# A change to a kernel

A Trainium2 kernel in raw Bass. Each change is traced through the code before it is run; then its result is given, and at the end why.

## The inputs

From the reference program:

~~~python
D_MODEL = 1024
BATCH = 1
SEQ = 256
DEPTH = 4
CHUNK = 64
N_MIXERS = 3
N_A = (DEPTH + 2) // 3
N_B = (DEPTH + 1) // 3
N_C = DEPTH // 3
D_FF = 2816
EPS = 1e-6
NEG_INF = -1e30
HEADS_A = 16
HEAD_DIM_A = D_MODEL // HEADS_A
LEFT_CHUNKS = 8
BAND = (LEFT_CHUNKS + 1) * CHUNK
REL_CLIP = 128
GMLP_CHUNK = 128
D_GATE = D_MODEL
GMLP_GROUPS = 8
GMLP_GROUP_DIM = D_GATE // GMLP_GROUPS
HEADS_C = 8
HEAD_DIM_C = D_MODEL // (2 * HEADS_C)
Q_BLOCK = 128
DEPTH_2 = 2
MEM_LEN = 256
NEG_INF_2 = -1e30
FORCE_SCORE = 1e4
CONV_CH = 512
CONV_WIDTH = 31
NSA_HEADS = 8
NSA_KV_GROUPS = 2
NSA_HEAD_DIM = 64
CMP_BLOCK = 32
CMP_STRIDE = 16
CMP_HIDDEN = 256
SLC_BLOCK = 64
N_SELECT = 16
WINDOW = 512
NSA_QBLOCK = 64
MLA_HEADS = 4
Q_RANK = 384
KV_RANK = 256
QK_NOPE = 128
QK_ROPE = 64
V_DIM = 128
ROPE_THETA = 10000.0
ATTN_QBLOCK = 128
REL_BUCKETS = 32
REL_MAX_DIST = 128
XATTN_HEADS = 4
XATTN_HEAD_DIM = 128
FFN_HIDDEN = -(-8 * D_MODEL // (3 * 256)) * 256
_drawn_inputs = setup_inputs
def setup_inputs(seed=0):
    out = dict(first_inputs(seed))
    for name, value in second_inputs(seed + 1).items():
        if name != "x":
            out[name + "_2"] = value
    return out
def setup_inputs(seed=0):
    import zlib
    import numpy as np
    out = dict(_drawn_inputs(seed))
    spreads = {}
    factors = {'b_ln_g': 3.661,
     'b_ln_b': 3.528,
     'rel_bias_2': 8.0,
     'norm_mix_2': 8.0,
     'norm_xattn_2': 8.0,
     'norm_mem_2': 8.0,
     'norm_ffn_2': 6.562,
     'norm_final_2': 2.704,
     'conv_b_2': 7.538,
     'conv_ln_g_2': 8.0,
     'conv_ln_b_2': 8.0,
     'cmp_pos_k_2': 8.0,
     'cmp_w1_k_2': 4.474,
     'cmp_b1_k_2': 8.0,
     'cmp_w2_k_2': 4.443,
     'cmp_b1_v_2': 8.0,
     'mla_norm_q_2': 8.0,
     'mla_norm_kv_2': 8.0}
    for name, (base, spread) in spreads.items():
        noise = np.random.default_rng([zlib.crc32(name.encode()), seed]).standard_normal(out[name].shape)
        drawn = base * np.exp(spread * noise) if base else spread * noise
        out[name] = jnp.asarray(drawn.astype(out[name].dtype))
    for name, factor in factors.items():
        out[name] = (out[name] * factor).astype(out[name].dtype)
    return out
~~~

## The kernel

This version passes the check below. Parts that the changes do not touch are left out, as marked.

~~~python
import math
from contextlib import ExitStack
import concourse.bass as bass
from concourse import mybir
F32 = mybir.dt.float32
F32R = mybir.dt.float32r
I32 = mybir.dt.int32
ALU = mybir.AluOpType
ACT = mybir.ActivationFunctionType
AX = mybir.AxisListType
P = 128
S = 256
NT = S // P
D = 1024
KD = D // P
# ... lines 16 to 19 left out
EPS = 1e-6
# ... lines 21 to 23 left out
DH = 64
# ... lines 25 to 31 left out
CMP_BLOCK = 32
CMP_STRIDE = 16
CMP_HIDDEN = 256
N_CMP = (S - CMP_BLOCK) // CMP_STRIDE + 1
# ... lines 36 to 45 left out
COL_MERGE = 3032
N_REST = COL_MERGE - COL_REST
R_GATE, R_CQ, R_CKV, R_KPE = 0, 24, 408, 664
TW = 257
SLOTS = 3
# ... lines 51 to 54 left out
    def __init__(self, sem, reached, step=1):
        self.sem, self.reached, self.step, self.count = sem, reached, step, 0
    def next(self, key):
        self.count += self.step
        self.reached[key] = self.count
        return self.step
    def at(self, key):
        return self.reached.get(key, 1)
    def has(self, key):
        return key in self.reached
class Banks:
    def __init__(self, tiles, taken, readers):
        self.tiles, self.taken, self.readers, self.n, self.owner = tiles, taken, readers, 0, {}
    def take(self, pe, key):
        i = self.n % len(self.tiles)
        self.n += 1
        if i in self.owner:
            for reader in self.readers:
                if reader.has(self.owner[i]):
                    pe.wait_ge(reader.sem, reader.at(self.owner[i]))
        self.owner[i] = key
        self.taken[key] = i
        return self.tiles[i]
    def of(self, key):
        return self.tiles[self.taken.get(key, 0)]
# ... lines 80 to 91 left out
def weight_chunks(w):
    out = []
    def cols(key, m, c0, n, each=256):
        for h, c in enumerate(range(c0, c0 + n, each)):
            nn = min(each, c0 + n - c)
            out.append(((*key, h), [(lambda s, n=nn, k=m.shape[0] // P: s[:, 0:k * n].rearrange("p (k n) -> p k n", k=k),
                                     m[:, c:c + nn].rearrange("(k p) n -> p k n", p=P))]))
    def rows(key, m, nk):
        n, total = m.shape[1], m.shape[0] // P
        for h, k0 in enumerate(range(0, total, nk)):
            out.append(((*key, h), [(lambda s, n=n, nk=min(nk, total - k0): s[:, 0:nk * n].rearrange("p (k n) -> p k n", k=nk),
                                     m[k0 * P:min(k0 + nk, total) * P, :].rearrange("(k p) n -> p k n", p=P))]))
# ... lines 104 to 117 left out
    for l in range(DEPTH2):
        w_in = w["w_in_2"][l]
        L = ("l2", l)
        for c in range(2):
            cols((*L, "glu", c), w_in, c * 512, 512)
        for h in range(2):
            out.append(((*L, "q", h), [
                (lambda s, c=c, g=g: s[:, :].rearrange("p (k c g d) -> p k c g d", k=KD, c=2, g=2)[:, :, c, g, :],
                 w_in[:, COL_Q + (4 * g + 2 * h + c) * DH:COL_Q + (4 * g + 2 * h + c + 1) * DH].rearrange("(k p) d -> p k d", p=P))
# ... lines 127 to 140 stand in the diff
        for c in range(2):
            cols((*L, "out", c), w["w_out_2"][l], c * 512, 512)
        cols((*L, "xq"), w["w_xq_2"][l], 0, 512)
        cols((*L, "xk"), w["w_xkv_2"][l], 0, 512)
        cols((*L, "xv"), w["w_xkv_2"][l], 512, 512)
# ... lines 146 to 151 stand in the diff
    whole = [len(key) > 2 and key[2] == "cmp" for key, _ in chunks]
    split_no = [n - sum(whole[:n]) for n in range(len(chunks))]
    with ExitStack() as ctx:
        def sb(name, shape, dt=F32):
            return ctx.enter_context(nc.sbuf_tensor("sb_" + name, shape, dt))
        def signal(name, step=1):
# ... lines 158 to 162 left out
        hT = Split(sb("hT_high", [P, KD, S], F32R), sb("hT_low", [P, KD, S], F32R))
        oT = Split(sb("oT_high", [P, KD, S], F32R), sb("oT_low", [P, KD, S], F32R))
        xn = sb("xn", [P, NT, D])
        gain_row = [sb(f"gain_row{i}", [P, D]) for i in range(2)]
        o_rows = sb("o_rows", [P, NT, D])
# ... lines 168 to 176 left out
        ssum = sb("ssum", [P, 8])
        mean_sq = sb("mean_sq", [P, 16])
        rstd = sb("rstd", [P, 16])
        stats = sb("stats", [P, 2, 6])
        moments = sb("moments", [P, NT, 2])
        tmp = sb("tmp", [P, 512])
# ... lines 183 to 191 left out
        junk = prT[:, :, :].rearrange("p a s -> p (a s)")
        diag = sc[:, :, :].rearrange("p a s -> p (a s)")[:, 0:4 * P].rearrange("p (n m) -> p n m", n=4)
        rtmp = o_rows[:, 0, :].rearrange("p (n m) -> p n m", n=4)
# ... lines 195 to 222 left out
        u_rows = part(NT * D, "p (t n) -> p t n", t=NT)
        g_rows = part(NT * D, "p (t n) -> p t n", t=NT)
        ws = part(GROUPS_B * P, "p (g s) -> p g s", g=GROUPS_B)
        wsT = part(GROUPS_B * P, "p (g s) -> p g s", g=GROUPS_B)
# ... lines 227 to 232 stand in the diff
        vwin = part(NT * P, "p (t n) -> p t n", t=NT)
        qsT = part(4 * S, "p (c s) -> p c s", c=4)
        kslcT = part(S)
        kwinT = part(S)
        vslc = part(NT * P, "p (t n) -> p t n", t=NT)
        hid_c = part(2 * 2 * 30, "p (v f n) -> p v f n", v=2, f=2)
        kcT = part(32)
        vc = part(2 * DH, "p (g d) -> p g d", g=2)
# ... lines 241 to 262 left out
        blk = flat[:, 4 * S:4 * S + 960].rearrange("p (v j g c) -> p v j g c", v=2, j=16, g=2)
# ... lines 264 to 271 left out
        small_loaded = signal("small_loaded", 16)
# ... lines 273 to 275 left out
        act_read = signal("act_read")
        dve_read = signal("dve_read")
        squared = signal("squared")
# ... lines 279 to 287 left out
        mean_ready = signal("mean_ready")
        rstd_ready = signal("rstd_ready")
        x_ready = signal("x_ready")
        rows_ready = signal("rows_ready")
# ... lines 292 to 295 left out
        G = Banks(psum[0:4], plan.setdefault("bank_g", {}), readers)
        SB = Banks(psum[4:6], plan.setdefault("bank_s", {}), readers)
        TB = Banks(psum[6:8], plan.setdefault("bank_t", {}), readers)
        chunk_end = plan.setdefault("chunk_end", {})
# ... lines 300 to 329 left out
        def gcol(key, k=0):
            t, r = col[key]
            return gT[:, t, r + k:r + k + 1]
# ... lines 333 to 363 left out
        def raw_view(key):
            n = chunk_index[key]
            return chunks[n][1][0][0](slots[n % SLOTS])
# ... lines 367 to 424 left out
        def settle(eng, ins, sig, key=None):
# ... lines 426 to 430 left out
        def units_of(st):
# ... lines 432 to 448 left out
            elif kind == "l2":
                for t in range(NT):
                    for br in range(3):
                        for h in range(NSA_HEADS):
                            g = h // 4
                            half = slice(DH * g, DH * g + DH)
                            q = qsT[half, h % 4, t * P:(t + 1) * P]
                            if br == 0:
# ... lines 457 to 459 left out
                                bias = relN[:, h, top:top - CMP_STRIDE * (kn - 1) - 1:-CMP_STRIDE]
                                v = [vc[0:kn, g, :]]
                            else:
                                kn = P * (t + 1)
                                k = (kslcT if br == 1 else kwinT)[half, 0:kn]
                                bias = rev(relN[:, h, :], t, kn)
# ... lines 466 to 469 left out
            elif kind == "mla":
                for t in range(NT):
                    for h in range(MLA_HEADS):
                        half = slice(DH * (h % 2), DH * (h % 2) + DH)
# ... lines 474 to 493 left out
        def _(pe):
            def arrived(key):
                n = chunk_index[key]
                if whole[n]:
                    pe.wait_ge(slot_loaded[n % SLOTS].sem, slot_loaded[n % SLOTS].at(key))
                else:
                    pe.wait_ge(low_ready.sem, low_ready.at(n))
            def mm(o, lhsT, rhs, start, stop):
                return nc.tensor.matmul(o, lhsT, rhs, start=start, stop=stop)
# ... lines 503 to 507 left out
            def product(key, pairs, width, rows=P, c0=0, bank=None, done=True):
                o = (G.take(pe, key) if bank is None else bank)[0:rows, c0:c0 + width]
                for n, (lhsT, rhs) in enumerate(pairs):
                    if awaited and n % 2 == 0:
                        pe.wait_ge(dve_read.sem, dve_read.at(awaited.pop(0)))
                    one = split_mm if type(lhsT) is Split else mm
                    ins = one(o, lhsT, rhs, n == 0, n == len(pairs) - 1)
                if done:
                    ins.then_inc(matmul_done.sem, matmul_done.next(key))
            def to_columns(key, one, nk, ready=None, nt=NT):
                banks = []
                for t in range(nt):
                    if ready:
                        pe.wait_ge(rows_ready.sem, rows_ready.at(ready(t)))
                    for b in range((nk + 1) // 2):
                        if t == 0:
                            banks.append(G.take(pe, (key, b)))
                        for kt in range(2 * b, min(2 * b + 2, nk)):
                            ins = one(banks[b][:, (kt % 2) * S + t * P:(kt % 2) * S + (t + 1) * P], t, kt)
                        if t == nt - 1:
                            ins.then_inc(transposed.sem, transposed.next((key, b)))
            def turned(src):
                return lambda o, t, kt: nc.tensor.transpose(o, src(t, kt), ident[:, :])
# ... lines 531 to 534 left out
            def columns_gemm(ckeys, key, src):
                c = 0
                for ckey in ckeys:
                    arrived(ckey)
                    s = view(ckey)
                    for h in range(s.high.shape[2] // P):
                        chunk_of[(key, c)] = ckey
# ... lines 542 to 552 stand in the diff
                    for t in range(NT):
                        last_one = ckey == ckeys[-1]
                        ekey = (key, t) if last_one else (key, "part", t)
                        product(ekey, [(src[:, k, t * P:(t + 1) * P], s[:, k, :]) for k in range(KD)], n, c0=c0, bank=banks[t],
                                done=last_one or t == NT - 1)
                        chunk_end[ckey] = ekey
                    c0 += n
            def output_gemm(st, ckeys, src):
                banks = [[(SB, TB)[t].take(pe, ((st, "y", c), t)) for c in range(2)] for t in range(NT)]
# ... lines 562 to 565 left out
                for t in range(NT):
                    for h, ckey in enumerate(ckeys[2:]):
                        s = view(ckey)
                        product(((st, "y", 1), t), [(src[:, k, t * P:(t + 1) * P], s[:, k, :]) for k in range(KD)], 256,
                                c0=h * 256, bank=banks[t][1], done=h == 1)
            def wide_gemm(st, ckeys, key, src, between=None):
                final = key[1] == "y"
                while awaited:
                    pe.wait_ge(dve_read.sem, dve_read.at(awaited.pop(0)))
                banks = [[((SB, TB)[t] if final else G).take(pe, (key, t, h)) for h in range(2)] for t in range(NT)]
# ... lines 576 to 585 left out
                for n in range(together):
# ... lines 587 to 593 left out
                    ins.then_inc(matmul_done.sem, matmul_done.next((key, "chunk", ckeys[n])))
# ... lines 595 to 605 left out
            def ffn(st):
                norm((st, "norm"), x, 0)
                for j in range(KF // 2):
                    banks = [G.take(pe, (st, "h", 2 * j + c)) for c in range(2)]
                    for u, kind in enumerate(("gate", "up")):
                        ckey = (st, kind, j, 0)
                        arrived(ckey)
                        s = view(ckey)
                        for c in range(2):
                            key = (st, "h", 2 * j + c) if u else (st, "gate", j)
                            product(key, [(s[:, k, c * P:(c + 1) * P], hT[:, k, :]) for k in range(KD)], S,
                                    c0=u * S, bank=banks[c], done=bool(u or c))
                            chunk_end[ckey] = key
                wide_gemm(st[0], [(st, "out", m) for m in range(KF // 2)], (st, "y"), hidT, set_up if st == stages[0] else None)
            def attention(st):
                units = units_of(st)
                banks = {}
# ... lines 623 to 648 left out
            def mixer(st):
                i = st[1]
                norm((st, "norm"), x, 0)
                if i % 3 == 1:
# ... lines 653 to 659 left out
                    for t in range(NT):
                        pe.wait_ge(rows_ready.sem, rows_ready.at((st, "v", t)))
# ... lines 662 to 667 left out
                else:
# ... lines 669 to 672 left out
                    pe.wait_ge(act_read.sem, act_read.at(((st, "qk", 3), 2)))
                    pe.wait_ge(dve_read.sem, dve_read.at(((st, "qk", 3), 3)))
                    pe.wait_ge(dve_read.sem, dve_read.at(((st, "v", 1), 1)))
                    pe.wait_ge(act_read.sem, act_read.at(((st, "v", 1), 0)))
# ... lines 677 to 679 left out
            def branches(st):
# ... lines 681 to 686 left out
                for h, names in enumerate((("tok", 0), ("tok", 1), "kslc", "vslc", "kwin", "vwin")):
                    ckey = (*L, "kv", h // 2)
                    arrived(ckey)
                    s = view(ckey)[:, :, (h % 2) * P:(h % 2 + 1) * P]
                    if names in ("vslc", "vwin"):
# ... lines 692 to 694 left out
                        chunk_end[ckey] = ((st, names), 1)
                    else:
                        chunk_of[(st, names)] = ckey
                        product((st, names), [(s[:, k, :], hT[:, k, :]) for k in range(KD)], S)
# ... lines 699 to 717 stand in the diff
                            product((st, "vc", g), [(hid_c[:, 1, f, g * N_CMP:(g + 1) * N_CMP], w2v[:, f, :]) for f in range(2)],
                                    DH, rows=N_CMP)
                pe.wait_ge(dve_step.sem, dve_step.at((st, "conv")))
# ... lines 721 to 727 left out
                wide_gemm("conv", [(*L, "conv", h) for h in range(2)], (st, "yconv"), oT)
                pe.wait_ge(dve_read.sem, dve_read.at((st, "vc", 1)))
                pe.wait_ge(act_read.sem, act_read.at((st, "kwin")))
# ... lines 731 to 739 stand in the diff
                    s = view((*L, "uq", h))
                    for g in range(2):
                        product((st, "qn", 2 * h + g), [(s[:, k, g * 192:g * 192 + P], hT[:, k, :]) for k in range(3)], S)
# ... lines 743 to 761 left out
                pe.wait_ge(act_read.sem, act_read.at((st, "kn", 3)))
# ... lines 763 to 768 left out
            def memory(st):
# ... lines 770 to 775 left out
                pe.wait_ge(act_read.sem, act_read.at(((st, "xk"), 2)))
                pe.wait_ge(dve_read.sem, dve_read.at(((st, "xk"), 3)))
                pe.wait_ge(dve_read.sem, dve_read.at(((st, "xv"), 1)))
                pe.wait_ge(act_read.sem, act_read.at(((st, "xv"), 0)))
# ... lines 780 to 804 left out
        def _(act):
            def copy(o, i, scale=1.0):
                return nc.scalar.activation(o, i, ACT.Copy, scale=scale)
            def row_gain(n):
                if n >= 2:
                    act.wait_ge(dve_read.sem, dve_read.at(("gain", row_gains[n - 2][0])))
                if n < len(row_gains):
                    key, src = row_gains[n]
# ... lines 813 to 815 left out
            def ahead(key, by=AHEAD):
                while split_to[0] <= min(chunk_index[key] + by, last_chunk):
                    n = split_to[0]
                    split_to[0] += 1
                    if whole[n]:
                        continue
                    act.wait_ge(slot_loaded[n % SLOTS].sem, slot_loaded[n % SLOTS].at(chunks[n][0]))
                    m = users(n)
                    if m is not None:
                        act.wait_ge(matmul_done.sem, matmul_done.at(chunk_end.get(chunks[m][0])))
                    i = split_no[n] % SLOTS
                    nc.scalar.activation(high[i][:, 0:filled(n)], slots[n % SLOTS][:, 0:filled(n)], ACT.Copy) \
                        .then_inc(high_ready.sem, high_ready.next(n))
            def squares_free():
                if squared.count:
                    act.wait_ge(squared.sem, squared.count)
# ... lines 832 to 878 left out
            def attention(st):
                units = units_of(st)
                for i in range(len(units) + 1):
                    if i < len(units):
# ... lines 883 to 886 left out
                        nc.scalar.activation(pr[:, i % 3, 0:u["kn"]], sc[:, i % 3, 0:u["kn"]], ACT.Exp, bias=nmax[:, i % 3:i % 3 + 1],
                                             accum_out=sums[:, u["t"], u["col"]:u["col"] + 1]) \
# ... lines 889 to 942 left out
            def branches(st):
# ... lines 944 to 948 left out
                src = w["cmp_w2_k_2"][l].rearrange("(f p) d -> p f d", p=P)
                for dst, src in ((w2k[:, :, 0, :], src), (w2k[:, :, 1, :], src),
                                 (w2v, w["cmp_w2_v_2"][l].rearrange("(f p) d -> p f d", p=P))):
                    act.dma_start(dst, src).then_inc(small_loaded.sem, small_loaded.next(st))
                pre(st, ("norm_mix_2", l))
                for j in (0, 2):
                    ahead((*L, "glu", 0, j // 2))
                    act.wait_ge(matmul_done.sem, matmul_done.at(((st, "glu", 0), j)))
                    copy(aT[:, j, :], G.of(((st, "glu", 0), j))[:, 0:S]).then_inc(act_read.sem, act_read.next(((st, "glu", 0), j)))
                for j in range(4):
                    ahead((*L, "glu", 1, j // 2))
                    act.wait_ge(matmul_done.sem, matmul_done.at(((st, "glu", 1), j)))
                    nc.scalar.activation(bT[:, j, :], G.of(((st, "glu", 1), j))[:, 0:S], ACT.Sigmoid) \
                        .then_inc(act_read.sem, act_read.next(((st, "glu", 1), j)))
                for j in (0, 2):
                    ahead((*L, "q", j // 2))
                    act.wait_ge(matmul_done.sem, matmul_done.at(((st, "q"), j)))
                    copy(qsT[:, j, :], G.of(((st, "q"), j))[:, 0:S]).then_inc(act_read.sem, act_read.next(((st, "q"), j)))
                for h, name, dst in ((0, ("tok", 0), tokT[:, 0, :]), (1, "kslc", kslcT), (2, "kwin", kwinT)):
                    ahead((*L, "kv", h))
                    act.wait_ge(matmul_done.sem, matmul_done.at((st, name)))
                    copy(dst, G.of((st, name))[:, 0:S]).then_inc(act_read.sem, act_read.next((st, name)))
# ... lines 971 to 977 left out
                for h in range(3):
                    ahead((*L, "rest", h))
                for t in range(NT):
# ... lines 981 to 1000 stand in the diff
                    bank = G.of(((st, "convT"), b))
                    for kt in (2 * b, 2 * b + 1):
                        ins = nc.scalar.activation(convT[:, kt, :], bank[:, (kt % 2) * S:(kt % 2 + 1) * S], ACT.Silu,
                                                   scale=gcol(("conv_ln_g_2", l), kt), bias=gcol(("conv_ln_b_2", l), kt))
                    ins.then_inc(act_read.sem, act_read.next(((st, "convT"), b)))
                    act.wait_ge(act_read.sem, act_read.at(((st, "convT"), b)))
                    copy(oT.high[:, 2 * b:2 * b + 2, :], convT[:, 2 * b:2 * b + 2, :]) \
                        .then_inc(act_step.sem, act_step.next(((st, "convT"), b)))
                for h in range(2):
                    ahead((*L, "conv", h))
                attention(st)
# ... lines 1012 to 1031 stand in the diff
                    ahead((*L, "uq", h // 2))
                    act.wait_ge(matmul_done.sem, matmul_done.at((st, "qn", h)))
                    copy(qnT[:, h, :], G.of((st, "qn", h))[:, 0:S]).then_inc(act_read.sem, act_read.next((st, "qn", h)))
                ahead((*L, "ukv", 0))
                for h in range(MLA_HEADS):
                    act.wait_ge(matmul_done.sem, matmul_done.at((st, "kn", h)))
                    copy(knT[:, h, :], G.of((st, "kn", h))[:, 0:S]).then_inc(act_read.sem, act_read.next((st, "kn", h)))
                act.wait_ge(transposed.sem, transposed.at(((st, "peT"), 0)))
                copy(qpT[:, :, :].rearrange("p h s -> p (h s)"), G.of(((st, "peT"), 0))[:, :]) \
                    .then_inc(act_read.sem, act_read.next(((st, "peT"), 0)))
# ... lines 1042 to 1049 left out
            def memory(st):
# ... lines 1051 to 1061 left out
                for j in (0, 2):
                    ahead((*L, "xq", j // 2))
                    act.wait_ge(matmul_done.sem, matmul_done.at(((st, "xq"), j)))
                    copy(xqT[:, j, :], G.of(((st, "xq"), j))[:, 0:S]).then_inc(act_read.sem, act_read.next(((st, "xq"), j)))
                columns((st, "mem"), lambda k: gcol(("norm_mem_2", l), k), lambda k: oT[:, k, :])
                for j in (0, 2):
                    ahead((*L, "xk", j // 2))
                    act.wait_ge(matmul_done.sem, matmul_done.at(((st, "xk"), j)))
                    copy(xkT[:, j, :], G.of(((st, "xk"), j))[:, 0:S]).then_inc(act_read.sem, act_read.next(((st, "xk"), j)))
# ... lines 1071 to 1115 left out
        def _(pool):
            def step(ins, key=None):
                settle(pool, ins, pool_step, key)
            def power(key, c0, n):
                pool.wait_ge(mean_ready.sem, mean_ready.at(key))
                pool.tensor_tensor(rstd[:, c0:c0 + n], mean_sq[:, c0:c0 + n], minus_half[:, 0:n], ALU.pow) \
                    .then_inc(rstd_ready.sem, rstd_ready.next(key))
# ... lines 1123 to 1138 left out
            for st in stages:
# ... lines 1140 to 1151 left out
                if kind == "l2":
                    step(pool.memset(causal, 0.0))
                    step(pool.affine_select(out=causal, in_=causal, compare_op=ALU.is_ge, fill=NEG, base=-P,
                                            pattern=[[1, TW]], channel_multiplier=1))
# ... lines 1156 to 1163 stand in the diff
                        power(((st, "mem"), t), 2 + t, 1)
                for t in range(NT):
                    if st in gain_for:
                        power((st, "post", t), t, 1)
# ... lines 1168 to 1170 left out
        def _(dve):
            V = nc.vector
            def step(ins, key=None):
                settle(dve, ins, dve_step, key)
            split_to = [0]
            def ahead(key, by=AHEAD):
                while split_to[0] <= min(chunk_index[key] + by, last_chunk):
                    n = split_to[0]
                    split_to[0] += 1
                    if whole[n]:
                        continue
                    dve.wait_ge(high_ready.sem, high_ready.at(n))
                    i, size = split_no[n] % SLOTS, filled(n)
                    V.tensor_tensor(low[i][:, 0:size], slots[n % SLOTS][:, 0:size], high[i][:, 0:size].bitcast(F32), ALU.subtract) \
                        .then_inc(low_ready.sem, low_ready.next(n))
            def tick(sig, key):
                dve.sem_inc(sig.sem, sig.next(key))
            def mean(key, c0, n, src, count):
                V.tensor_scalar(mean_sq[:, c0:c0 + n], src, 1.0 / count, EPS, ALU.mult, ALU.add) \
                    .then_inc(mean_ready.sem, mean_ready.next(key))
            def mean_of_halves(n, t, c, s0, key, factor=1.0):
                f2 = factor ** 2
                dve.wait_ge(squared.sem, squared.at((n, t, 0)))
                step(V.tensor_scalar(mean_sq[:, c:c + 1], ssum[:, s0:s0 + 1], 1.0 / (D * f2), EPS / f2, ALU.mult, ALU.add))
                dve.wait_ge(squared.sem, squared.at((n, t, 1)))
                V.scalar_tensor_tensor(mean_sq[:, c:c + 1], ssum[:, s0 + 1:s0 + 2], 1.0 / (D * f2), mean_sq[:, c:c + 1],
                                       ALU.mult, ALU.add).then_inc(mean_ready.sem, mean_ready.next(key))
            def row_factor(n, t, d0=0):
                mean_of_halves(n, t, 2 + t, 4 + 2 * t, (n, t))
                dve.wait_ge(rstd_ready.sem, rstd_ready.at((n, t)))
                V.tensor_scalar(diag[:, d0 + t, :], ident[:, :], rstd[:, 2 + t:3 + t], None, ALU.mult) \
                    .then_inc(rows_ready.sem, rows_ready.next((n, t)))
            def turn(st):
                factor = 1.0 if st[0] == "mix" else 0.5
                gkey = gain_for.get(st)
                for t in range(NT):
                    if gkey:
# ... lines 1208 to 1210 left out
                        for h in range(2):
                            half = slice(h * 512, (h + 1) * 512)
# ... lines 1213 to 1216 left out
                    for h in range(2):
                        half = slice(h * 512, (h + 1) * 512)
# ... lines 1219 to 1238 left out
            def columns(n, gain, dst, nk=KD):
                for b in range((nk + 1) // 2):
                    dve.wait_ge(act_step.sem, act_step.at((n, b)))
                    bank = G.of((n, b))
                    for kt in range(2 * b, min(2 * b + 2, nk)):
                        src = bank[:, (kt % 2) * S:(kt % 2 + 1) * S]
# ... lines 1245 to 1342 left out
            def mixer(st):
# ... lines 1344 to 1381 left out
                else:
# ... lines 1383 to 1404 left out
                    if i % 3 == 2:
# ... lines 1406 to 1411 left out
                        dve.wait_ge(rstd_ready.sem, rstd_ready.at((st, "subln")))
                        lambda_init = 0.8 - 0.6 * math.exp(-0.3 * i)
                        step(V.tensor_scalar(rstd[:, 0:16], rstd[:, 0:16], 1.0 - lambda_init, None, ALU.mult))
                        for t in range(NT):
# ... lines 1416 to 1418 left out
                            ins.then_inc(rows_ready.sem, rows_ready.next((st, "o", t)))
# ... lines 1420 to 1423 left out
            def merge(st, name, n):
                k = (st, name)
                if n == 2:
                    dve.wait_ge(act_read.sem, act_read.at(((st, "merge", 5), 1)))
                for t in range(NT):
# ... lines 1429 to 1435 stand in the diff
                        if n:
                            ins = V.tensor_tensor(m, m, tmp[:, :], ALU.add)
                            if n == 2 and h == 1:
                                settle(dve, ins, rows_ready, (st, "merged", t))
                            else:
                                step(ins)
            def branches(st):
# ... lines 1443 to 1466 left out
                for n, (c0, c1) in enumerate(((0, 512), (512, N_REST))):
                    for h in ((0, 1), (2,))[n]:
                        ahead((*L, "rest", h))
                    for t in range(NT):
# ... lines 1471 to 1476 stand in the diff
                        for half in range(2):
                            src = tok2[:, v, g, half * CMP_STRIDE:half * CMP_STRIDE + N_CMP * CMP_STRIDE] \
                                .rearrange("p (c r) -> p r c", r=CMP_STRIDE)[:, 0:CMP_STRIDE:2, :]
                            t_, r = col[(("cmp_pos_k_2", "cmp_pos_v_2")[v], l)]
                            pos = gT[:, t_, r + 8 * half:r + 8 * half + 8].unsqueeze(2).broadcast_to([P, 8, N_CMP])
                            ins = V.tensor_tensor(blk[:, v, 8 * half:8 * half + 8, g, :], src, pos, ALU.add)
                    ins.then_inc(dve_read.sem, dve_read.next((st, "blk", v)))
                step(V.memset(glu[:, :, 0:TAPS - 1], 0.0))
# ... lines 1485 to 1496 stand in the diff
                        wt = convwT[:, l, tap * CT + c:tap * CT + c + 1]
                        src = glu[:, c, tap:tap + S]
                        if tap == 0:
                            ins = V.tensor_scalar(convT[:, c, :], src, wt, gcol(("conv_b_2", l), c), ALU.mult, ALU.add)
# ... lines 1501 to 1514 stand in the diff
                    step(V.bn_aggr(moments[:, t, :], stats[:, 0, :]))
                mean((st, "conv"), 4, 2, moments[:, :, 1], 1.0)
                dve.wait_ge(rstd_ready.sem, rstd_ready.at((st, "conv")))
# ... lines 1518 to 1529 left out
                dve.wait_ge(act_read.sem, act_read.at(((st, "merge", 3), 1)))
                merge(st, "yconv", 0)
                dve.wait_ge(pool_step.sem, pool_step.at(("relN", l)))
                attention(st, sparse(st))
                columns((st, "oT"), None, lambda k: oT[:, k, :], 4)
# ... lines 1535 to 1561 stand in the diff
                    ins = V.tensor_tensor(r[3], x1, sin, ALU.mult)
                    settle(dve, ins, dve_read, key)
                    for o1, o2 in outs:
                        step(V.tensor_tensor(o1, r[0], r[1], ALU.subtract))
# ... lines 1566 to 1692 left out
    for _ in range(3):
# ... lines 1694 to 1702 left out
~~~

## The check

Each version is built for the chip and then run in the instruction-level simulator with its race detector on. The run must end, and the outputs must be finite and agree with the reference within bounds. A version can fail by a data race, a semaphore race, a deadlock, NaN or inf, wrong values, a read of memory that it has not written, or a refusal by the build. The simulator fills memory that was never written with NaN and refuses most reads of bytes that still belong to an earlier tile.

## Change 1, to the kernel above

~~~diff
--- before.py
+++ after.py
@@ -127,14 +127,14 @@
                 for c in range(2) for g in range(2)]))
         cols((*L, "kv"), w_in, COL_KV, 768)
         cols((*L, "rest"), w_in, COL_REST, N_REST)
-        for v in range(2):
-            rows((*L, "cmp", v), w[("cmp_w1_k_2", "cmp_w1_v_2")[v]][l], 8)
-        for c in range(4):
+        for c in range(6):
             cols((*L, "merge", c), w_in, COL_MERGE + c * 512, 512)
+            if c in (1, 2):
+                gate = [out.pop() for _ in range(2)][::-1]
+                rows((*L, "cmp", c - 1), w[("cmp_w1_k_2", "cmp_w1_v_2")[c - 1]][l], 8)
+                out[-2:] = [out[-2], gate[0], out[-1], gate[1]]
         rows((*L, "conv"), w["w_branch_conv_2"][l], 2)
         rows((*L, "nsa"), w["w_branch_nsa_2"][l], 2)
-        for c in range(4, 6):
-            cols((*L, "merge", c), w_in, COL_MERGE + c * 512, 512)
         cols((*L, "uq"), w["w_uq_2"][l], 0, 768, 384)
         rows((*L, "ukv"), w["w_ukv_2"][l], 2)
         rows((*L, "mla"), w["w_branch_mla_2"][l], 2)
@@ -146,6 +146,11 @@
         rows((*L, "xo"), w["w_xo_2"][l], 2)
         ffn(("ff3", l), w["w_gate_up_2"][l], w["w_down_2"][l])
     return out
+def gate_keys(L, c):
+    own = [(*L, "merge", c, h) for h in range(2)]
+    if c not in (1, 2):
+        return own
+    return [(*L, "cmp", c - 1, 0), own[0], (*L, "cmp", c - 1, 1), own[1]]
 def build(nc, w, out, plan, stop=None):
     chunks = weight_chunks(w)
     chunk_index = {key: n for n, (key, _) in enumerate(chunks)}
@@ -227,6 +232,7 @@
         used[0] = 0
         merge_gate = part(NT * 2 * D, "p (t n) -> p t n", t=NT)
         merged = merge_gate[:, :, 0:D]
+        gate_half = [merge_gate[:, :, c * 512:(c + 1) * 512] for c in range(4)] + [o_rows[:, :, 512:D], xn[:, :, 512:D]]
         relN = part(NSA_HEADS * TW, "p (h w) -> p h w", h=NSA_HEADS)
         causal = part(TW)
         rest = part(NT * N_REST, "p (t n) -> p t n", t=NT)
@@ -542,11 +548,13 @@
                         product((key, c), [(s[:, k, h * P:(h + 1) * P], src[:, k, :]) for k in range(KD)], S)
                         chunk_end[ckey] = (key, c)
                         c += 1
-            def rows_gemm(ckeys, key, src, banks=None):
+            def rows_gemm(ckeys, key, src, banks=None, before=None):
                 if banks is None:
                     banks = [G.take(pe, (key, t)) for t in range(NT)]
                 c0 = 0
-                for ckey in ckeys:
+                for h, ckey in enumerate(ckeys):
+                    if before:
+                        before(h)
                     arrived(ckey)
                     s = view(ckey)
                     n = s.high.shape[2]
@@ -699,19 +707,26 @@
                         chunk_end[ckey] = (st, names)
                 rows_gemm([(*L, "rest", h) for h in range(2)], (st, "rest", 0), hT)
                 rows_gemm([(*L, "rest", 2)], (st, "rest", 1), hT)
-                pe.wait_ge(small_loaded.sem, small_loaded.at(st))
-                for v in range(2):
-                    pe.wait_ge(dve_read.sem, dve_read.at((st, "blk", v)))
-                    for f in range(2):
-                        for h in range(2):
-                            arrived((*L, "cmp", v, h))
-                        product((st, "hid", v, f), [(raw_view((*L, "cmp", v, j // 8))[:, j % 8, f * P:(f + 1) * P],
-                                                     blk[:, v, j, :, :].rearrange("p g c -> p (g c)")) for j in range(16)], 30)
-                    for h in range(2):
-                        chunk_end[(*L, "cmp", v, h)] = (st, "hid", v, 1)
-                for c in range(4):
-                    rows_gemm([(*L, "merge", c, h) for h in range(2)], (st, "merge", c), hT)
-                    if c == 2:
+                for c in range(6):
+                    banks = None
+                    if c in (1, 2):
+                        v = c - 1
+                        pe.wait_ge(dve_read.sem, dve_read.at((st, "blk", v)))
+                        hid_banks = [G.take(pe, (st, "hid", v, f)) for f in range(2)]
+                        banks = [G.take(pe, ((st, "merge", c), t)) for t in range(NT)]
+                    def compress(h):
+                        arrived((*L, "cmp", v, h))
+                        wv = raw_view((*L, "cmp", v, h))
+                        for f in range(2):
+                            for j in range(8):
+                                ins = mm(hid_banks[f][:, 0:30], wv[:, j, f * P:(f + 1) * P],
+                                         blk[:, v, 8 * h + j, :, :].rearrange("p g c -> p (g c)"), h == 0 and j == 0, h == 1 and j == 7)
+                            key = (st, "hid", v, f) if h else (st, "hid half", v, f)
+                            ins.then_inc(matmul_done.sem, matmul_done.next(key))
+                        chunk_end[(*L, "cmp", v, h)] = key
+                    rows_gemm([(*L, "merge", c, h) for h in range(2)], (st, "merge", c), hT, banks, compress if banks else None)
+                    if c == 3:
+                        pe.wait_ge(small_loaded.sem, small_loaded.at(st))
                         pe.wait_ge(act_read.sem, act_read.at((st, "hid", 1, 1)))
                         product((st, "kc"), [(w2k[:, f, :, :].rearrange("p u d -> p (u d)"), hid_c[:, 0, f, :]) for f in range(2)], 30)
                         for g in range(2):
@@ -731,9 +746,7 @@
                 attention(st)
                 output_columns(st, 4)
                 wide_gemm("nsa", [(*L, "nsa", h) for h in range(2)], (st, "ynsa"), oT)
-                for c in range(4, 6):
-                    rows_gemm([(*L, "merge", c, h) for h in range(2)], (st, "merge", c), hT)
-                to_columns((st, "latT"), turned(lambda t, kt: xn[:, t, kt * P:(kt + 1) * P]), 5, lambda t: (st, "latent"))
+                to_columns((st, "latT"), turned(lambda t, kt: rest[:, t, R_CQ + kt * P:R_CQ + (kt + 1) * P]), 5, lambda t: (st, "latent"))
                 pe.wait_ge(dve_read.sem, dve_read.at(((st, "latT"), 2)))
                 for h in range(2):
                     arrived((*L, "uq", h))
@@ -981,20 +994,26 @@
                     act.wait_ge(dve_read.sem, dve_read.at(((st, "rest", 0), t)))
                 gates = rest[:, :, R_GATE:R_GATE + 24]
                 nc.scalar.activation(gates, gates, ACT.Sigmoid).then_inc(act_step.sem, act_step.next((st, "gates")))
-                for v in range(2):
-                    for f in range(2):
-                        act.wait_ge(matmul_done.sem, matmul_done.at((st, "hid", v, f)))
-                        nc.scalar.activation(hid_c[:, v, f, :], G.of((st, "hid", v, f))[:, 0:30], ACT.Gelu_apprx_tanh,
-                                                  bias=gcol((("cmp_b1_k_2", "cmp_b1_v_2")[v], l), f)) \
-                            .then_inc(act_read.sem, act_read.next((st, "hid", v, f)))
-                for v in range(2):
-                    for h in range(2):
-                        ahead((*L, "cmp", v, h))
-                for c in range(4):
+                for t in range(NT):
+                    act.wait_ge(dve_read.sem, dve_read.at(((st, "rest", 1), t)))
+                    for n, (c0, c1) in enumerate(((R_CQ, R_CKV), (R_CKV, R_KPE))):
+                        squares_free()
+                        nc.scalar.activation(junk[:, 0:c1 - c0], rest[:, t, c0:c1], ACT.Square,
+                                             accum_out=ssum[:, 2 * n + t:2 * n + t + 1]) \
+                            .then_inc(squared.sem, squared.next((st, "latent", n, t)))
+                for c in range(6):
+                    for key in gate_keys(L, c):
+                        ahead(key)
+                    if c in (1, 2):
+                        v = c - 1
+                        for f in range(2):
+                            act.wait_ge(matmul_done.sem, matmul_done.at((st, "hid", v, f)))
+                            nc.scalar.activation(hid_c[:, v, f, :], G.of((st, "hid", v, f))[:, 0:30], ACT.Gelu_apprx_tanh,
+                                                 bias=gcol((("cmp_b1_k_2", "cmp_b1_v_2")[v], l), f)) \
+                                .then_inc(act_read.sem, act_read.next((st, "hid", v, f)))
                     for t in range(NT):
-                        ahead((*L, "merge", c, t))
                         act.wait_ge(matmul_done.sem, matmul_done.at(((st, "merge", c), t)))
-                        nc.scalar.activation(merge_gate[:, t, c * 512:(c + 1) * 512], G.of(((st, "merge", c), t))[:, :], ACT.Sigmoid) \
+                        nc.scalar.activation(gate_half[c][:, t, :], G.of(((st, "merge", c), t))[:, :], ACT.Sigmoid) \
                             .then_inc(act_read.sem, act_read.next(((st, "merge", c), t)))
                 for b in range(2):
                     act.wait_ge(transposed.sem, transposed.at(((st, "convT"), b)))
@@ -1012,20 +1031,6 @@
                 columns((st, "oT"), None, lambda k: oT[:, k, :], 4)
                 for h in range(2):
                     ahead((*L, "nsa", h))
-                for c in range(4, 6):
-                    for t in range(NT):
-                        ahead((*L, "merge", c, t))
-                        act.wait_ge(matmul_done.sem, matmul_done.at(((st, "merge", c), t)))
-                        act.wait_ge(dve_read.sem, dve_read.at(((st, "ynsa"), 1, 1)))
-                        nc.scalar.activation(merge_gate[:, t, (c - 2) * 512:(c - 1) * 512], G.of(((st, "merge", c), t))[:, :],
-                                             ACT.Sigmoid).then_inc(act_read.sem, act_read.next(((st, "merge", c), t)))
-                for t in range(NT):
-                    act.wait_ge(dve_read.sem, dve_read.at(((st, "rest", 1), t)))
-                    for n, (c0, c1) in enumerate(((R_CQ, R_CKV), (R_CKV, R_KPE))):
-                        squares_free()
-                        nc.scalar.activation(junk[:, 0:c1 - c0], rest[:, t, c0:c1], ACT.Square,
-                                             accum_out=ssum[:, 2 * n + t:2 * n + t + 1]) \
-                            .then_inc(squared.sem, squared.next((st, "latent", n, t)))
                 columns((st, "latT"), lambda k: gcol(("mla_norm_q_2", l), k) if k < 3 else gcol(("mla_norm_kv_2", l), k - 3),
                         lambda k: hT[:, k, :], 5)
                 for h in range(MLA_HEADS):
@@ -1156,8 +1161,8 @@
                     pool.wait_ge(table_loaded.sem, table_loaded.at(st))
                     step(pool.affine_select(out=relN, in_=relN, compare_op=ALU.is_ge, fill=NEG, base=-P,
                                             pattern=[[0, NSA_HEADS], [1, TW]], channel_multiplier=1), ("relN", i))
+                    power((st, "latent"), 4, 4)
                     power((st, "conv"), 4, 2)
-                    power((st, "latent"), 4, 4)
                 if kind == "xattn":
                     step(pool.memset(zeros, 0.0), ("zeros", i))
                     for t in range(NT):
@@ -1429,7 +1434,7 @@
                     for h in range(2):
                         dve.wait_ge(matmul_done.sem, matmul_done.at((k, "chunk", ("l2", st[1], name[1:], 1))))
                         bank = G.of((k, t, h))
-                        gate = merge_gate[:, t, min(n, 1) * D + h * 512:min(n, 1) * D + (h + 1) * 512]
+                        gate = gate_half[2 * n + h][:, t, :]
                         m = merged[:, t, h * 512:(h + 1) * 512]
                         ins = V.tensor_tensor(m if n == 0 else tmp[:, :], bank[:, :], gate, ALU.mult)
                         settle(dve, ins, dve_read, (k, t, h))
@@ -1471,6 +1476,20 @@
                         dve.wait_ge(matmul_done.sem, matmul_done.at(((st, "rest", n), t)))
                         V.tensor_copy(rest[:, t, c0:c1], G.of(((st, "rest", n), t))[:, 0:c1 - c0]) \
                             .then_inc(dve_read.sem, dve_read.next(((st, "rest", n), t)))
+                for n, (c0, c1) in enumerate(((R_CQ, R_CKV), (R_CKV, R_KPE))):
+                    dve.wait_ge(squared.sem, squared.at((st, "latent", 1, 1)))
+                    ins = V.tensor_scalar(mean_sq[:, 4 + 2 * n:6 + 2 * n], ssum[:, 2 * n:2 * n + 2], 1.0 / (c1 - c0), EPS,
+                                          ALU.mult, ALU.add)
+                    if n:
+                        ins.then_inc(mean_ready.sem, mean_ready.next((st, "latent")))
+                    else:
+                        step(ins)
+                dve.wait_ge(rstd_ready.sem, rstd_ready.at((st, "latent")))
+                for n, (c0, c1) in enumerate(((R_CQ, R_CKV), (R_CKV, R_KPE))):
+                    for t in range(NT):
+                        step(V.tensor_scalar(rest[:, t, c0:c1], rest[:, t, c0:c1],
+                                             rstd[:, 4 + 2 * n + t:5 + 2 * n + t], None, ALU.mult))
+                tick(rows_ready, (st, "latent"))
                 dve.wait_ge(tok_loaded.sem, tok_loaded.at(st))
                 for v in range(2):
                     for g in range(2):
@@ -1485,12 +1504,21 @@
                 dve.wait_ge(act_read.sem, act_read.at(((st, "glu", 1), 3)))
                 dve.wait_ge(dve_read.sem, dve_read.at(((st, "glu", 0), 3)))
                 step(V.tensor_tensor(glu[:, :, TAPS - 1:TAPS - 1 + S], aT, bT, ALU.mult))
-                for v in range(2):
-                    for h in range(2):
-                        ahead((*L, "cmp", v, h))
+                shared = [key for c in range(6) for key in gate_keys(L, c)]
+                def gate_ahead(key):
+                    ahead(key)
+                    if key == (*L, "merge", 4, 0):
+                        compressed()
+                def compressed():
+                    dve.wait_ge(matmul_done.sem, matmul_done.at((st, "kc")))
+                    V.tensor_copy(kcT[:, 0:30], G.of((st, "kc"))[:, 0:30]).then_inc(dve_read.sem, dve_read.next((st, "kc")))
+                    for g in range(2):
+                        dve.wait_ge(matmul_done.sem, matmul_done.at((st, "vc", g)))
+                        V.tensor_copy(vc[0:N_CMP, g, :], G.of((st, "vc", g))[0:N_CMP, 0:DH]) \
+                            .then_inc(dve_read.sem, dve_read.next((st, "vc", g)))
                 for tap in range(TAPS):
-                    if tap % 4 == 3:
-                        ahead((*L, "merge", tap // 8, tap // 4 % 2))
+                    if tap % 2 == 1:
+                        gate_ahead(shared.pop(0))
                     for c in range(CT):
                         if tap:
                             dve.wait_ge(dve_step.sem, dve_step.count - CT + 1)
@@ -1501,14 +1529,8 @@
                         else:
                             ins = V.scalar_tensor_tensor(convT[:, c, :], src, wt, convT[:, c, :], ALU.mult, ALU.add)
                         ins.then_inc(dve_step.sem, dve_step.next((st, "conv")))
-                dve.wait_ge(matmul_done.sem, matmul_done.at((st, "kc")))
-                V.tensor_copy(kcT[:, 0:30], G.of((st, "kc"))[:, 0:30]).then_inc(dve_read.sem, dve_read.next((st, "kc")))
-                for g in range(2):
-                    dve.wait_ge(matmul_done.sem, matmul_done.at((st, "vc", g)))
-                    V.tensor_copy(vc[0:N_CMP, g, :], G.of((st, "vc", g))[0:N_CMP, 0:DH]) \
-                        .then_inc(dve_read.sem, dve_read.next((st, "vc", g)))
-                for h in range(2):
-                    ahead((*L, "merge", 3, h))
+                for key in shared:
+                    gate_ahead(key)
                 for t in range(NT):
                     dve.wait_ge(transposed.sem, transposed.at((st, "conv_rows", t)))
                     step(V.bn_stats(stats[:, 0, :], TB.of((st, "conv_rows", t))[:, :]))
@@ -1535,27 +1557,10 @@
                 for h in range(2):
                     ahead((*L, "nsa", h))
                 merge(st, "ynsa", 1)
-                for c in range(4, 6):
-                    for h in range(2):
-                        ahead((*L, "merge", c, h))
-                for n, (c0, c1) in enumerate(((R_CQ, R_CKV), (R_CKV, R_KPE))):
-                    dve.wait_ge(squared.sem, squared.at((st, "latent", 1, 1)))
-                    ins = V.tensor_scalar(mean_sq[:, 4 + 2 * n:6 + 2 * n], ssum[:, 2 * n:2 * n + 2], 1.0 / (c1 - c0), EPS,
-                                          ALU.mult, ALU.add)
-                    if n:
-                        ins.then_inc(mean_ready.sem, mean_ready.next((st, "latent")))
-                    else:
-                        step(ins)
-                dve.wait_ge(rstd_ready.sem, rstd_ready.at((st, "latent")))
-                for n, (c0, c1) in enumerate(((R_CQ, R_CKV), (R_CKV, R_KPE))):
-                    for t in range(NT):
-                        step(V.tensor_scalar(xn[:, t, c0 - R_CQ:c1 - R_CQ], rest[:, t, c0:c1],
-                                             rstd[:, 4 + 2 * n + t:5 + 2 * n + t], None, ALU.mult))
-                tick(rows_ready, (st, "latent"))
                 columns((st, "latT"), lambda k: gcol(("mla_norm_q_2", l), k) if k < 3 else gcol(("mla_norm_kv_2", l), k - 3),
                         lambda k: hT[:, k, :], 5)
                 def rotate(x1, x2, cos, sin, shape, outs, key):
-                    r = [rtmp[:, n, 0:shape[0] * shape[1]].rearrange("p (h d) -> p h d", h=shape[0]) for n in range(4)]
+                    r = [tmp[:, n * DH:(n + 1) * DH].rearrange("p (h d) -> p h d", h=shape[0]) for n in range(4)]
                     step(V.tensor_tensor(r[0], x1, cos, ALU.mult))
                     step(V.tensor_tensor(r[1], x2, sin, ALU.mult))
                     step(V.tensor_tensor(r[2], x2, cos, ALU.mult))
~~~

### Trace

1. Hunks in order.
   - Chunk list: all the merge chunks now precede conv and nsa. The cmp halves interleave with merge 1 and merge 2.
   - `gate_keys` gives that order.
   - `gate_half` adds `o_rows[:, :, 512:D]` and `xn[:, :, 512:D]`.
   - `rows_gemm` gains `before`.
   - PE: `compress` runs inside merges 1 and 2; kc/vc move after merge 3; merges 4 and 5 come early; latents transpose from `rest`.
   - ACT: latent squares come first, then gates 0 to 5.
   - Pool: the latent power precedes the conv power.
   - DVE: the merge gate index changes, latents scale early and in place, `gate_ahead` and `compressed` are added, and `rotate` scratch moves to `tmp`.

2. Chunk list by hand. At c=1, `out` ends with m10, m11; both are popped, `rows` appends cmp00, cmp01, and the slice assignment gives cmp00, m10, cmp01, m11. The right side is evaluated first, so `out[-2]` and `out[-1]` are the two cmp chunks. `gate_keys` gives the same order, and PE calls `before(0)`, m10, `before(1)`, m11. c=2 is alike. The orders agree.

3. Accumulation. Each `hid_banks[f]` gets j=0..7 for h=0 with start only at the first, then j=0..7 for h=1 with stop at the last. The merge products between them use two other banks of G. A start flag clears bits only in its own bank, as the Trainium skill's PSUM page states, so the partial sum survives. Sixteen blocks times 30 columns match the removed product.

4. Bank rotation, with merge 0 in banks 0, 1. hid 0 takes 2, 3; merge 1 takes 0, 1 after ACT reads merge 0; hid 1 takes 2, 3 after ACT reads hid 0; merge 2 takes 0, 1; merge 3 takes 2, 3 after hid 1 is read. kc and vc0 take 0, 1; vc1 takes 2 after merge 3 row 0 is read. Merge 4 takes 3 and 0, so it needs DVE's read of kc. Merge 5 takes 1, 2, the vc banks. Nothing is taken before its reader can run.

5. Does `compressed` close a cycle? The value of `AHEAD` is left out; take 2. DVE at m40 first needs the high half of m50. ACT makes it in `ahead(m40)` at c=4, needing the split chunk three back, m31, done by PE. That needs no kc. DVE then waits on kc, which PE issues after merge 3, and reads it. ACT's `ahead(m41)` wants m51, whose high buffer holds m40, which needs PE's merge 4 and so the kc read. DVE's wait was for m50, already made. The ring is open. ACT has read merge 3 before c=4, so vc1's bank is free as well.

6. Can the whole chunks stall the three raw slots? Raw order is cmp00, m10, cmp01, m11, cmp10, m20. m20 reuses the slot of cmp01, and ACT asks for it while on m11. PE frees cmp01 after `compress(1)`, which needs m10's split, blk 0 and the merge 1 banks. Those need the merge 0 sigmoid, issued at c=0. DVE makes m10's low half during early taps, after blk. `chunk_end` for cmp h=0 is the new "hid half" key, which has its own increment. No cycle appears.

7. Tap counts. `shared` holds 2+4+4+2+2+2 = 16 keys. Odd taps of 31 are 1..29, fifteen pops, leaving m51 for the trailing loop. m40 is entry 12, popped at tap 25, so `compressed` runs once. The conv dependency still waits on `dve_step.count - CT + 1`; the inserted instructions use other semaphores.

8. Latent scaling. DVE waits for square (1,1), the last ACT square, before computing means and before writing `rest` in place. ACT squares wait on the copies of `rest` 1. `mean_ready` and the Pool both go latent then conv, so counts agree. `rstd` columns 4:8 are consumed by settled steps before conv writes 4:6. `tick` follows settled steps, so PE sees whole latents. The transpose columns R_CQ to R_CQ+640 end at 664 = R_KPE: five blocks, right. Pool's latent power sits behind `table_loaded`; what releases that load is left out, and a dependence on conv work would stall there.

9. Gates. Merge n uses `gate_half[2n+h]`: 0,1 in place under `merged`, then 2,3, then o_rows and xn. Merge 0 waits for `("merge", 3)`, row 1; merge 2 waits for `("merge", 5)`, row 1. Do attentions overwrite 512:D? NSA output is 8 x 64 = 512 columns, MLA 4 x 128 = 512, and conv 512, so the lower half is enough. `rtmp`, which covered all of `o_rows` row 0, is the old user that would have destroyed gate 4; the hunk moves it. The xn latents, 640 columns wide, would have met gate 5; they now stay in `rest`.

10. `rotate` scratch. `tmp` is 512 wide and four views of 64 fit. Each view is exactly 64 elements whatever `shape` is, so `shape` must multiply to 64. The uq chunks hold two heads, giving 2 x 32 = 64; a key rotated for both row tiles is also 2 x 32. The calls are left out, so this remains open but is consistent. Merge's `tmp` uses are on DVE, each settled.

11. Lifetime of `blk` and its source. Formerly ACT waited for hid (1,1) before any gate write. Now gate 0 is written with no wait on blk. Does `merge_gate` alias `flat`, where `blk` occupies 1024:1984? If it did, gates 0 and 1, row 0, would fall on 0:1024, possibly `tok2`, unordered. The definition of `flat` is left out. Were `flat` a view of `o_rows`, gate 4 comes after hid 1 is read and is ordered. Printed lines show no overlap.

12. `junk` is `prT`; the squares now precede attention, and DVE waited on all of them before attention, where ACT waits on DVE's `maxed` before it writes `prT`, so those later writes are ordered. Squares use `ssum` 0:4, as before.

13. Weighing. The order, banks, chunk ring, semaphores and gate columns all close. The riskiest new access is ACT's gate write into `o_rows[:, :, 512:D]`, closed by the `rotate` line that now uses `tmp`. What remains lies in unprinted lines: a race through `flat`, or a shape refusal in `rotate`. The forecast is that the version passes, with a race the next most likely result.

Verdict before the run: it passes the check (chance of passing: 66 in 100).

### Result

The version passed the check.

## Why change 1 passed

A near version deadlocked:

~~~text
DeadlockException: Deadlock detected!
simulate(): machine quiescent with 24 timeline(s) still parked — deadlock:
  core 0 I-17656: parked on SemWait { wait: SyncWait { sync_type: semaphore, id: 116, ant_name: Some("dve_read"), wait_mode: sem_ge_imm, wait_value: Some(474), wait_reg: None }, receive_overhead_ns: 12 }
  core 0 I-28338: parked on SemWait { wait: SyncWait { sync_type: semaphore, id: 113, ant_name: Some("matmul_done"), wait_mode: sem_ge_imm, wait_value: Some(616), wait_reg: None }, receive_overhead_ns: 8 }
[cut]
~~~

From that version to this one:

~~~diff
--- before.py
+++ after.py
@@ -1506,7 +1506,18 @@
                 step(V.tensor_tensor(glu[:, :, TAPS - 1:TAPS - 1 + S], aT, bT, ALU.mult))
                 shared = [key for c in range(6) for key in gate_keys(L, c)]
+                def gate_ahead(key):
+                    ahead(key)
+                    if key == (*L, "merge", 4, 0):
+                        compressed()
+                def compressed():
+                    dve.wait_ge(matmul_done.sem, matmul_done.at((st, "kc")))
+                    V.tensor_copy(kcT[:, 0:30], G.of((st, "kc"))[:, 0:30]).then_inc(dve_read.sem, dve_read.next((st, "kc")))
+                    for g in range(2):
+                        dve.wait_ge(matmul_done.sem, matmul_done.at((st, "vc", g)))
+                        V.tensor_copy(vc[0:N_CMP, g, :], G.of((st, "vc", g))[0:N_CMP, 0:DH]) \
+                            .then_inc(dve_read.sem, dve_read.next((st, "vc", g)))
                 for tap in range(TAPS):
                     if tap % 2 == 1:
-                        ahead(shared.pop(0))
+                        gate_ahead(shared.pop(0))
                     for c in range(CT):
                         if tap:
@@ -1520,11 +1531,5 @@
                         ins.then_inc(dve_step.sem, dve_step.next((st, "conv")))
                 for key in shared:
-                    ahead(key)
-                dve.wait_ge(matmul_done.sem, matmul_done.at((st, "kc")))
-                V.tensor_copy(kcT[:, 0:30], G.of((st, "kc"))[:, 0:30]).then_inc(dve_read.sem, dve_read.next((st, "kc")))
-                for g in range(2):
-                    dve.wait_ge(matmul_done.sem, matmul_done.at((st, "vc", g)))
-                    V.tensor_copy(vc[0:N_CMP, g, :], G.of((st, "vc", g))[0:N_CMP, 0:DH]) \
-                        .then_inc(dve_read.sem, dve_read.next((st, "vc", g)))
+                    gate_ahead(key)
                 for t in range(NT):
                     dve.wait_ge(transposed.sem, transposed.at((st, "conv_rows", t)))
~~~

The easiest place to break was the PSUM bank ring of G. Counting from merge 0 in banks 0 and 1, kc takes 0, vc takes 1 and 2, and merge 4 takes 3 and 0. `Banks.take` therefore makes PE wait for DVE's read of kc before merge 4.

The near version called `ahead(key)` on every shared key first and copied kc afterwards. Its last key, `(*L, "merge", 5, 1)`, needs a high half from ACT. That is the third split chunk after `(*L, "merge", 4, 0)`, so with `split_no[n] % SLOTS` and `SLOTS = 3` it reuses that chunk's buffer, and ACT waits for merge 4's product. PE waited for kc, ACT for PE, DVE for ACT.

The message fits: `dve_read` at 474 is likely PE taking the kc bank, and `matmul_done` at 616 likely ACT. DVE's wait on `high_ready` is not in the uncut part.

Here `if key == (*L, "merge", 4, 0): compressed()` reads kc and vc before DVE asks for that last half. PE reaches kc after merge 3, which needs only earlier chunks.

The rule comes from the code: a bank or buffer must be released before its releasing engine waits on work that needs it.

On a chip. No chip run of this version is shown, and a pass in the simulator leaves that open.

The trace in hindsight. The forecast was right. Steps 4 and 5 decided it: the kc bank under merge 4, and m51's buffer held by m40. The recounts agree: 16 shared keys, 15 odd taps, m40 popped at tap 25, latent columns ending at 664.

Step 5 rested on a guess, "take 2", for the unprinted `AHEAD`; a value of 3 would make `ahead` at m40 ask for m51 before `compressed()`, closing the ring. Steps 8 to 11 rested partly on left-out lines: the release of `table_loaded`, the attention widths, the `rotate` shapes and the definition of `flat`. The pass settles these doubts for the check. Step 13 named the gate write into `o_rows` as riskiest, while the near version broke at the ring of step 5.

To carry over. When a copy that frees a PSUM bank is moved among look-ahead splits on one engine, find the product that next takes the bank and the split buffer that waits for that product, and check that the copy is issued before the engine asks for that split.
